# A change to a kernel

A Trainium2 kernel in Tile. Each change is traced through the code before it is run; then its result is given, and at the end why.

## The inputs

From the reference program:

~~~python
D_MODEL = 1024
BATCH = 1
SEQ = 2048
DEPTH = 2
GRID_W = 64
CTX_LEN = 256
D_MIX = D_MODEL
N_GROUPS = 4
GROUP_W = D_MIX // N_GROUPS
HEAD_DIM = 64
NORM_EPS = 1e-6
ROPE_BASE = 10000.0
NEG_INF = -1e30
CONV_W = 4
LRU_BLOCKS = GROUP_W // HEAD_DIM
LRU_BLOCK = GROUP_W // LRU_BLOCKS
LRU_C = 8.0
GDN_HEADS = GROUP_W // HEAD_DIM
GDN_CHUNK = 64
GDN_INV_STEPS = GDN_CHUNK.bit_length() - 2
RET_HEADS = GROUP_W // HEAD_DIM
RET_CHUNK = 64
SWA_HEADS = GROUP_W // HEAD_DIM
SWA_KV_HEADS = 2
SWA_GROUP = SWA_HEADS // SWA_KV_HEADS
SWA_KV_W = SWA_KV_HEADS * HEAD_DIM
WINDOW = 128
SWA_BLOCK = WINDOW
IN_SPLITS = (
    ('lru_x', GROUP_W), ('lru_z', GROUP_W),
    ('gdn_qkv', 3 * GROUP_W), ('gdn_z', GROUP_W), ('gdn_alpha', 2 * GDN_HEADS), ('gdn_beta', 2 * GDN_HEADS),
    ('ret_q', GROUP_W), ('ret_k', GROUP_W), ('ret_v', GROUP_W), ('ret_z', GROUP_W),
    ('swa_q', GROUP_W), ('swa_k', SWA_KV_W), ('swa_v', SWA_KV_W), ('swa_z', GROUP_W),
)
~~~

The reference program's inputs, by name, type and shape:

~~~text
x: float32 [1, 2048, 1024]
c: float32 [1, 1024]
ctx: float32 [1, 256, 1024]
c_ctx: float32 [1024]
w_mod: float32 [2, 1024, 3072]
b_mod: float32 [2, 3072]
pre_norm_g: float32 [2, 1024]
post_norm_g: float32 [2, 1024]
w_in: float32 [2, 1024, 3344]
w_out: float32 [2, 1024, 1024]
lru_conv_w: float32 [2, 4, 256]
lru_conv_b: float32 [2, 256]
lru_w_r: float32 [2, 2, 4, 64, 64]
lru_b_r: float32 [2, 2, 256]
lru_w_i: float32 [2, 2, 4, 64, 64]
lru_b_i: float32 [2, 2, 256]
lru_lambda: float32 [2, 2, 256]
gdn_conv_w: float32 [2, 4, 768]
gdn_a_log: float32 [2, 2, 4]
gdn_dt_bias: float32 [2, 2, 4]
gdn_norm_g: float32 [2, 64]
ret_decay_logit: float32 [2, 2, 4]
swa_sink: float32 [2, 4]
~~~

## The kernel

This version passes the check below. Parts that the changes do not touch are left out, as marked.

~~~python
import concourse.bass as bass
import concourse.tile as tile
from concourse import mybir
F32 = mybir.dt.float32
F32R = mybir.dt.float32r
BF = mybir.dt.bfloat16
F16 = mybir.dt.float16
AF = mybir.ActivationFunctionType
ALU = mybir.AluOpType
AX = mybir.AxisListType
PSUM = bass.MemoryType.PSUM
DRAM = bass.MemoryType.DRAM
D = 1024
KT = 8
NT = 18
NB = 9
NTOK = 2304
# ... lines 18 to 20 left out
W_AB, W_AF, W_B, W_C = 0, 272, 1296, 2320
# ... lines 22 to 29 left out
R_W = 2140
ORDER_B = [1, 0] + list(range(17, 1, -1))
CORDER_B = [3, 2, 1, 0] + list(range(35, 3, -1))
# ... lines 33 to 39 stand in the diff
        self.x, self.ctx, self.cpk, self.w_mod = x, ctx, cpk, w_mod
        self.fpk, self.rpk, self.w_in, self.w_out, self.lru_w = fpk, rpk, w_in, w_out, lru_w
        self.consts, self.rope, self.out = consts, rope, out
# ... lines 43 to 54 stand in the diff
        tc = self.tc
        with tc.tile_pool(name="dram", bufs=1, space=DRAM) as self.dp, \
             tc.tile_pool(name="const", bufs=1) as self.cp, \
# ... lines 58 to 67 stand in the diff
    def weave(self, streams):
        now = 0.0
        live = [[g, 0.0, None] for g in streams]
        while live:
            pick = None
            for st in live:
                if st[2] is not None:
# ... lines 75 to 77 left out
                if st[1] <= now:
                    pick = st
                    break
            if pick is None:
                rest = [st[1] for st in live if st[2] is None]
                assert rest, "streams wait for each other"
# ... lines 84 to 111 left out
    def setup(self):
        nc, cp, dp = self.nc, self.cp, self.dp
        C = self.t(cp, [128, C_W], "C")
        nc.sync.dma_start(C, self.consts)
        self.C = C
        self.id = C[:, C_ID:C_ID + 128]
        self.bfid = self.t(cp, [128, 128], "bfid", BF)
        nc.vector.tensor_copy(self.bfid, self.id)
        self.bfm = self.t(cp, [128, 256], "bfm", BF)
        nc.vector.tensor_copy(self.bfm, C[:, C_ML:C_ML + 256])
        self.id16 = self.t(cp, [128, 128], "id16", F16)
        nc.vector.tensor_copy(self.id16, self.id)
        self.i16 = self.t(cp, [128, 64], "i16", F16)
        nc.vector.tensor_copy(self.i16, C[:, C_I64:C_I64 + 64])
        self.n16 = self.t(cp, [128, 64], "n16", F16)
# ... lines 127 to 134 left out
        self.x1 = self.t(dp, [NTOK, D], "x1")
        self.modd = self.t(dp, [DEPTH, 2, 3 * D], "modd")
# ... lines 137 to 148 left out
        self.law = self.t(dp, [NB, 128, 2, 2, 256], "lawd")
# ... lines 150 to 175 left out
    def mod_scale(self, mp):
        nc = self.nc
        cs = self.t(mp, [128, 16], "cs")
        nc.sync.dma_start(cs, self.cpk)
        th = self.t(mp, [128, 16], "cth")
        nc.scalar.activation(th, cs, AF.Tanh, scale=0.5)
        nc.vector.tensor_scalar(cs, cs, 0.5, None, op0=MULT)
        self.csil = self.t(self.lp, [128, 16], "csil")
        nc.vector.scalar_tensor_tensor(self.csil, th, 1.0, cs, op0=ADD, op1=MULT)
    def mod(self, l, part, mp, bufs):
        nc = self.nc
        n = 2 - part
        ps = self.sc()
        for kt in range(KT):
            wt = self.t(mp, [128, n * 1024], f"wmod{part}", bufs=bufs)
            nc.sync.dma_start(wt, self.w_mod[l, kt * 128:(kt + 1) * 128, part * 2048:part * 2048 + n * 1024])
            for j in range(2 * n):
                nc.tensor.matmul(ps[32 * j:32 * j + 2, :512], self.csil[:, 2 * kt:2 * kt + 2], wt[:, 512 * j:512 * j + 512],
                                 start=kt == 0, stop=kt == KT - 1, tile_position=(0, 32 * j))
            yield 0.9, 6
        row = self.t(mp, [128, 2, 256], "cth2").rearrange("p a n -> p (a n)")
        for j in range(2 * n):
            nc.vector.tensor_copy(row[32 * j:32 * j + 2], ps[32 * j:32 * j + 2, :512])
            nc.sync.dma_start(self.modd[l, :, part * 2048 + 512 * j:part * 2048 + 512 * j + 512], row[32 * j:32 * j + 2])
# ... lines 200 to 216 left out
    def norm_block(self, b, pool):
# ... lines 218 to 237 left out
        for k2 in range(KT // 2):
# ... lines 239 to 243 left out
            h = self.t(pool, [128, 2, 256], "nh", bufs=2)
# ... lines 245 to 262 left out
    def load_w(self, src, off, stage):
        nc = self.nc
        ws = [self.t(self.wp, [128, 2, 1024], "w", F32R, 8) for _ in range(KT)]
        n = 0
        for i in range(2):
            sl = slice(i * 512, i * 512 + 512)
            for kt, w in enumerate(ws):
                pool, tag, bufs = stage[n % len(stage)]
                n += 1
                raw = self.t(pool, [128, 512], tag, bufs=bufs)
                nc.sync.dma_start(raw, src[kt * 128:(kt + 1) * 128, off + i * 512:off + i * 512 + 512])
                nc.scalar.copy(w[:, 0, sl], raw)
                (nc.gpsimd if kt % 2 else nc.vector).tensor_tensor(w[:, 1, sl], raw, w[:, 0, sl].bitcast(F32), op=SUB)
        return ws
    def dense_tok(self, ps, hh, s, ws, c0, n):
        for kt in range(KT):
            sl = slice(s * 128, (s + 1) * 128)
            self.mm(ps, hh[:, 0, kt, sl], ws[kt][:, 0, c0:c0 + n], kt == 0, False)
            self.mm(ps, hh[:, 0, kt, sl], ws[kt][:, 1, c0:c0 + n], False, False)
            self.mm(ps, hh[:, 1, kt, sl], ws[kt][:, 0, c0:c0 + n], False, kt == KT - 1)
# ... lines 283 to 285 left out
    def dense_tok2(self, ps, hh, s, ws):
        sl = slice(s * 128, (s + 1) * 128)
        for kt in range(KT):
            for a, c in ((0, 0), (0, 1), (1, 0)):
                for k in range(2):
                    self.mm(ps[k], hh[:, a, kt, sl], ws[kt][:, c, 512 * k:512 * k + 512], kt == 0 and a + c == 0, kt == KT - 1 and a == 1)
            yield 1.3, 0
    def dense_feat(self, ps, hh, ws, c0):
        for kt in range(KT):
            sl = slice(c0, c0 + 128)
            self.mm(ps, ws[kt][:, 0, sl], hh[:, 0, kt], kt == 0, False)
            self.mm(ps, ws[kt][:, 1, sl], hh[:, 0, kt], False, False)
            self.mm(ps, ws[kt][:, 0, sl], hh[:, 1, kt], False, kt == KT - 1)
# ... lines 299 to 303 left out
        self.nc.vector.scalar_tensor_tensor(dst, tmp, 1.0, src, op0=ADD, op1=MULT)
    def layer(self, l):
        tc = self.tc
# ... lines 307 to 324 stand in the diff
        nc.sync.dma_start(raw, self.w_in[l, :, W_AB:W_AB + 272].rearrange("(k p) n -> p k n", p=128))
        nc.scalar.copy(wt[:, 0], raw)
        nc.vector.tensor_tensor(wt[:, 1], raw, wt[:, 0].bitcast(F32), op=SUB)
        wt = [wt[:, :, kt] for kt in range(KT)]
        wf = self.w
        cw = self.t(pa, [128, 6, 4], "gcw")
        nc.vector.tensor_scalar(cw.rearrange("p f k -> p (f k)"), self.f[:, F_GCW:F_GCW + 24], 0.5, None, op0=MULT)
        self.ab = self.t(self.lp, [128, NT, 16], "ab")
        self.lru_setup(pa)
        self.lprev = None
        self.hh, self.normed, self.dense = {}, -1, -1
        def norms():
            for b in range(NB):
                yield lambda b=b: self.dense >= b - 2
                yield from self.norm_block(b, pa)
        xbs = {}
        def dense():
            for b in range(NB):
                yield lambda b=b: self.normed >= b
                hh = self.hh[b]
                xb = self.t(pa, [128, 8, 272], "xb", bufs=2)
                xbs[b] = xb
                for f2 in range(4):
                    ps = self.pd() if f2 % 2 else self.pg()
                    p3 = ps.rearrange("p (i n) -> p i n", i=2)
                    for i in range(2):
                        f = 2 * f2 + i
                        yield from self.dense_feat(p3[:, i], hh, wf, f * 128)
                    nc.scalar.copy(xb[:, 2 * f2:2 * f2 + 2, 2:258], p3)
                if b <= 1:
                    nc.gpsimd.memset(xb[:, :, 0:2], 0.0)
                else:
                    nc.gpsimd.tensor_copy(xb[:, :, 0:2], xbs[b - 1][:, :, 256:258])
                    nc.gpsimd.tensor_copy(xbs[b - 1][:, :, 258:259], xb[:, :, 2:3])
                if b == 0 or b == NB - 1:
                    nc.gpsimd.memset(xb[:, :, 258:259], 0.0)
                self.dense = b
                for s in range(2):
                    t = 2 * b + s
                    ps = self.pd() if s else self.pg()
                    yield from self.dense_tok(ps[:, :272], hh, s, wt, 0, 272)
                    nc.scalar.copy(self.ab[:, t], ps[:, :16])
                    if t >= 2 or not self.last:
                        th = self.t(pa, [128, 256], "azt")
                        zz = self.t(pa, [128, 256], "azz", bufs=2)
                        self.silu2(zz, th, ps[:, 16:272])
                        nc.sync.dma_start(self.gz[t], zz)
            self.w = self.load_w(self.w_in[l], W_B, [(pa, "nx", 3)] * 3 + [(pa, "nj", 1)] + [(pa, "nh", 2)] * 2)
            with self.tc.high_priority(1000):
                self.gdn_gates(pa)
        def convs():
            for b in range(NB):
                need = b if b in (0, NB - 1) else b + 1
                yield lambda need=need: self.dense >= need
                self.conv_block(b, xbs[b], cw, pa)
                yield from self.lru_block(b, xbs[b], pa)
        self.weave([norms(), convs(), dense()])
    def conv_block(self, b, xb, cw, pa):
        nc = self.nc
        fl = lambda a: a.rearrange("p f n -> p (f n)")
        for f2 in range(3):
            z = self.t(pa, [128, 2, 256], "cz", bufs=2)
            for i in range(2):
                f = 2 * f2 + i
                nc.vector.tensor_scalar(z[:, i], xb[:, f, 0:256], cw[:, f, 0:1], None, op0=MULT)
                for j in range(1, 4):
                    nc.vector.scalar_tensor_tensor(z[:, i], xb[:, f, j:j + 256], cw[:, f, j:j + 1], z[:, i], op0=MULT, op1=ADD)
            th = self.t(pa, [128, 2, 256], "cth2")
            nc.scalar.activation(th, z, AF.Tanh)
            nc.vector.scalar_tensor_tensor(fl(z), fl(th), 1.0, fl(z), op0=ADD, op1=MULT)
            nc.sync.dma_start(self.hg[b, :, 2 * f2:2 * f2 + 2], z)
    def pass_b(self, pp):
# ... lines 397 to 406 stand in the diff
        self.gA = [[self.t(pp, [128, 8, 2, 64], f"gA{i}{j}", F16) for j in range(2)] for i in range(2)]
        self.gfree = list(self.gA)
        self.gYT = self.t(pp, [128, 8, 2, 64], "gYT", F16)
        for Z in self.gA[0] + self.gA[1] + [self.gYT]:
            nc.gpsimd.memset(Z, 0.0)
# ... lines 412 to 418 stand in the diff
                yield lambda i=i: self.taken >= i
                if i % 2 == 0:
                    hh = self.load_h(t // 2)
                if i == NT - 1:
                    pa_, pb_ = self.pd(), self.pd()
                    yield from self.dense_tok2((pa_, pb_), hh, t % 2, wb)
                else:
                    pa_ = self.pd()
                    yield from self.dense_tok(pa_, hh, t % 2, wb, 0, 512)
                    pb_ = self.pd()
                    yield from self.dense_tok(pb_, hh, t % 2, wb, 512, 512)
                rets.append((t, pa_, pb_))
            yield lambda: not self.busy[0]
            self.w = self.load_w(self.w_in[l], W_C, [(pp, tag, 1) for tag in ("law", "gh6", "ggcB", "gF", "gbm")])
        rets = []
        self.taken = 0
        def ret():
            for t in SEQ:
                yield lambda: len(rets) > 0
                steps = self.ret_tile(*rets.pop(0), pp)
                yield from (self.ahead(steps, 1500) if t in SEQ[:3] else steps)
# ... lines 440 to 447 left out
    def ret_setup(self, sp):
        nc, C = self.nc, self.C
# ... lines 450 to 454 left out
        self.rD = self.t(sp, [128, 2, 2, 128], "rD")
        tmp = self.t(sp, [128, 4, 64], "rota").rearrange("p (d a) e -> p d (a e)", d=2)
        for h in range(4):
# ... lines 458 to 460 left out
            nc.vector.tensor_tensor(self.rD[:, h % 2, h // 2], tmp[:, 0], tmp[:, 1], op=ADD)
# ... lines 462 to 471 left out
    def rotate(self, dst, src, n, cos, sin, pool):
        nc = self.nc
        a = self.t(pool, [128, 4, 64], "rota")
        nc.vector.tensor_tensor(a[:, :n], src.rearrange("p (h d) -> p h d", d=64), cos[:, None].to_broadcast([128, n, 64]), op=MULT)
        c = self.t(pool, [128, 4, 2, 32], "rotb")
# ... lines 477 to 479 left out
    def ret_tile(self, t, pa, pb, pp):
        nc = self.nc
        q_on = t >= 2 or not self.last
        qk = self.t(pp, [128, 512], "rqk")
        v = self.t(pp, [128, 256], "rv")
        nc.scalar.copy(v, pb[:, :256])
        if q_on:
            th = self.t(pp, [128, 4, 64], "rota").rearrange("p a b -> p (a b)")
# ... lines 488 to 516 left out
        pt = self.pm()
# ... lines 518 to 567 left out
    def ret_out(self, t, pp):
# ... lines 569 to 574 left out
        o0 = self.t(pp, [128, 256], "roo")
        nc.sync.dma_start(o0, self.Or[t])
        zz = self.t(pp, [128, 256], "roz")
        nc.sync.dma_start(zz, self.rz[t])
        po = self.pm()
        for h in range(4):
            self.mm(po[:, h * 64:(h + 1) * 64], q[:, h * 128:(h + 1) * 128], S[:, h * 64:(h + 1) * 64])
# ... lines 582 to 587 left out
        sq = self.t(pp, [128, 4, 64], "rosq")
# ... lines 589 to 595 left out
        pt = self.pm()
        for i in range(2):
            nc.tensor.transpose(pt[:, i * 128:(i + 1) * 128], o0[:, i * 128:(i + 1) * 128], self.id)
        y = self.t(pp, [128, 2, 128], "roy")
        nc.scalar.copy(y, pt[:, :256].rearrange("p (i n) -> p i n", i=2))
        nc.sync.dma_start(self.yT[t // 2, :, 4:6, s * 128:(s + 1) * 128], y)
        yield 0.22, 0
    def gdn_gates(self, sp):
        nc, C, lp = self.nc, self.C, self.lp
        f = lambda a: a.rearrange("p t u -> p (t u)")
        al = self.t(sp, [128, 18, 8], "gal")
        nc.vector.tensor_tensor(al, self.ab[:, :, 0:8], self.rb[:, None, 0:8].to_broadcast([128, NT, 8]), op=ADD)
        g = self.t(sp, [128, 18, 8], "gg")
        self.softplus(sp, f(g), f(al), 144, "g")
        ea = self.t(sp, [128, 8], "gea")
# ... lines 611 to 616 left out
        ps = self.sc()
        self.mm(ps[:, 0:144], C[:, C_TRIF:C_TRIF + 128], f(g))
        self.mm(ps[:, 144:288], C[:, C_TRIB:C_TRIB + 128], f(g))
        self.mm(ps[:, 288:432], C[:, C_BLK:C_BLK + 128], f(g))
# ... lines 621 to 632 left out
        for c in range(2):
            p2 = ps[:, 512 + 144 * c:656 + 144 * c]
            self.mm(p2, C[:, C_SEL + 128 * c:C_SEL + 128 * c + 128], f(g))
# ... lines 636 to 639 left out
        for lo, n in ((0, 16), (16, 2)):
            pt = pts[:, 32 * lo:32 * lo + 128]
            nc.tensor.transpose(pt[:8 * n, 0:128], f(gc)[:, 8 * lo:8 * (lo + n)], self.id)
            st = self.t(sp, [128, 128], "azz", bufs=2)
# ... lines 644 to 650 stand in the diff
        t8 = lambda tag, dt=F32, bufs=1: self.t(pp, [128, 8, 64], tag, dt, bufs)
        p8 = lambda ps: ps.rearrange("p (u e) -> p u e", e=64)
        yield lambda: not self.busy[0]
        self.busy[0] = 1
        h6 = self.t(pp, [128, 6, 128], "gh6")
        nc.sync.dma_start(h6, self.hg[t // 2, :, :, (t % 2) * 128:(t % 2) * 128 + 128])
        gcB = t8("ggcB")
# ... lines 658 to 665 left out
        sq = t8("gF")
        nc.scalar.activation(sq.rearrange("p u e -> p (u e)"), ptk, AF.Square)
        rs = self.t(pp, [128, 8], "grs", bufs=2)
# ... lines 669 to 677 stand in the diff
        b2 = lambda a: a[:, None].to_broadcast([128, 2, 4, 64])
        sc = lambda a: a[:, t].rearrange("p (d h) -> p d h", d=2)[:, :, :, None].to_broadcast([128, 2, 4, 64])
        ms = lambda m: m[:, :, None].to_broadcast([128, 2, 4, 64])
        d4 = lambda a: a.rearrange("p (d h) i -> p d h i", d=2)
        pt = self.pm()
        for i in range(4):
            nc.tensor.transpose(pt[:, i * 128:(i + 1) * 128], qk[:, i * 128:(i + 1) * 128], self.id)
        qkT = self.t(pp, [128, 512], "gqkT")
        nc.scalar.copy(qkT, pt)
        yield 0.44, 0.8
        F = t8("gF")
        nc.gpsimd.tensor_tensor(F, gcB, self.gc[:, t, :, None].to_broadcast([128, 8, 64]), op=SUB)
        nc.vector.scalar_tensor_tensor(F, F, -1.0, F, op0=MULT, op1=MINO)
        nc.scalar.activation(F, F, AF.Exp)
        bm = t8("gbm")
        nc.gpsimd.tensor_tensor(d4(bm), ms(self.mST), sc(self.bt), op=MULT)
# ... lines 694 to 700 stand in the diff
                r = slice(64 * par, 64 * par + 64)
                for c in range(2):
                    cs = slice(64 * c, 64 * c + 64)
                    kk = qkT[r, 256 + hp * 128 + 64 * c:256 + hp * 128 + 64 * c + 64]
                    self.mm(pg[cs, par, hp * 64:hp * 64 + 64], kk, kk)
                    if out_on:
                        self.mm(pg[cs, par, 128 + hp * 64:128 + hp * 64 + 64], kk, qkT[r, hp * 128 + 64 * c:hp * 128 + 64 * c + 64])
        for par in range(2):
            hv = lambda a: a.rearrange("p (d hp par) i -> p d hp par i", d=2, par=2)[:, :, :, par]
            gsrc = lambda o: pg[:, par, o:o + 128].rearrange("p (hp i) -> p hp i", i=64)[:, None].to_broadcast([128, 2, 2, 64])
            nc.vector.tensor_tensor(hv(F), gsrc(0), hv(F), op=MULT)
            if out_on:
                ka = KA[:, :, :, 1].rearrange("p d (hp par) i -> p d hp par i", par=2)[:, :, :, par]
                nc.vector.tensor_tensor(ka, gsrc(128), hv(FI), op=MULT)
        T = bm
        nc.gpsimd.tensor_tensor(T, bm, F, op=MULT)
# ... lines 717 to 726 left out
        diag(lambda r, c: nc.scalar.copy(Ah[r, :, c], T[r]))
# ... lines 728 to 732 left out
        YT = self.gYT
        diag(lambda r, c: nc.vector.tensor_tensor(YT[r, :, c], Ah[r, :, c], lev(0)[r], op=MULT))
        Y = t8("gY", F16)
        diag(lambda r, c: nc.vector.transpose(Y[r], YT[r, :, c]))
        yield 0, 1.5
        for k in range(1, 6):
            p1 = p8(self.pg())
            for u in range(8):
                self.mm(p1[:, u], st(Ah, u), Y[:, u])
            M = t8("gM", F16)
# ... lines 743 to 745 left out
            for u in range(8):
                self.mm(p2[:, u], st(YT, u), M[:, u])
            if k == 5:
                p3 = p8(self.pg())
                for u in range(8):
                    diag(lambda r, c: self.mm(p3[r, u], M[r, u], YT[r, u, c]))
            Y = t8("gY", F16)
            nc.scalar.copy(Y, p2)
            if k == 5:
                diag(lambda r, c: nc.scalar.copy(YT[r, :, c], p3[r]))
# ... lines 756 to 761 left out
        for u in range(8):
            for A in (Ah, Al):
                self.mm(pr[:, u], st(A, u), Y[:, u], False, u == 7 and A is Al)
        self.gfree.append(slot)
        Rh = t8("gRh", F16)
        nc.scalar.mul(Rh, pr, -1024.0)
        Rl = t8("gRl", F16)
# ... lines 769 to 810 left out
        for x in range(2):
            pm = self.pm().rearrange("p (h n) -> p h n", h=4)
            pc = self.pm()[:, :256].rearrange("p (h n) -> p h n", h=4)
# ... lines 814 to 871 left out
    def gdn_out(self, t, pp):
# ... lines 873 to 896 left out
        pt = self.pm()
# ... lines 898 to 903 left out
    def lru_setup(self, sp):
# ... lines 905 to 907 left out
        self.lW = W
        x = self.t(sp, [128, 4], "lx")
        nc.vector.tensor_scalar(x, self.f[:, F_LAM:F_LAM + 4], -1.0, None, op0=MULT)
        lsp = self.t(sp, [128, 4], "lsp")
        self.softplus(sp, lsp, x, 4, "l")
        self.l4 = self.t(sp, [128, 4], "l4")
        nc.vector.tensor_scalar(self.l4, lsp, 4.0, None, op0=MULT)
        self.l4n = self.t(sp, [128, 4], "l4n")
        nc.vector.tensor_scalar(self.l4n, lsp, -4.0, None, op0=MULT)
        self.lbh = self.t(sp, [128, 8], "lbh")
        nc.vector.tensor_scalar(self.lbh, self.f[:, F_BR:F_BR + 8], 0.5, None, op0=MULT)
    def lru_block(self, b, xb, pp):
        nc = self.nc
        f = self.f
        u = self.t(pp, [128, 2, 256], "lu")
        for ft in range(2):
            nc.scalar.activation(u[:, ft], xb[:, 6 + ft, 0:256], AF.Identity, scale=f[:, F_LCW + 4 * ft:F_LCW + 4 * ft + 1], bias=f[:, F_LCB + ft:F_LCB + ft + 1])
            for j in range(1, 4):
                nc.vector.scalar_tensor_tensor(u[:, ft], xb[:, 6 + ft, j:j + 256], f[:, F_LCW + 4 * ft + j:F_LCW + 4 * ft + j + 1], u[:, ft], op0=MULT, op1=ADD)
        aws, ths = [], []
        for d in range(2):
            th = self.t(pp, [128, 2, 256], "lthr"), self.t(pp, [128, 2, 256], "lthi", bufs=2)
            for ft in range(2):
                ps = self.pm().rearrange("p (a n) -> p a n", a=2)
                for ri in range(2):
                    self.mm(ps[:, ri], self.lW[:, d, ri, ft], u[:, ft])
                    k = 4 * ri + 2 * d + ft
                    nc.scalar.activation(th[ri][:, ft], ps[:, ri], AF.Tanh, scale=0.5, bias=self.lbh[:, k:k + 1])
                yield 0.86, 0.5
            aw = self.t(pp, [128, 2, 2, 256], "law", bufs=2)
            a, w = aw[:, 0], aw[:, 1]
            for ft in range(2):
                k = 2 * d + ft
                nc.scalar.activation(a[:, ft], th[0][:, ft], AF.Exp, scale=self.l4n[:, k:k + 1], bias=self.l4n[:, k:k + 1])
                nc.scalar.activation(w[:, ft], th[0][:, ft], AF.Tanh, scale=self.l4[:, k:k + 1], bias=self.l4[:, k:k + 1])
# ... lines 943 to 953 left out
        for ft in range(2):
            init = 0.0 if self.lprev is None else self.lprev[ft]
# ... lines 956 to 960 left out
        nc.sync.dma_start(self.law[b], aws[1])
    def lru_back(self, b, prev, pp):
        nc = self.nc
        hs = []
        for ft in range(2):
            aw = self.t(pp, [128, 2, 256], "law")
            nc.sync.dma_start(aw, self.law[b, :, :, ft])
            h = aw[:, 1]
            init = 0.0 if prev is None else prev[ft]
# ... lines 970 to 973 left out
            if b > 0 or not self.last:
                hf = self.t(pp, [128, 256], "lhf")
                nc.sync.dma_start(hf, self.hl[b, :, ft])
                nc.gpsimd.tensor_tensor(hf, hf, h, op=ADD)
                nc.sync.dma_start(self.hl[b, :, ft], hf)
        return hs
# ... lines 980 to 988 stand in the diff
            for b in range(NB):
                yield lambda b=b: len(pend) < 3
# ... lines 991 to 993 left out
                for s in range(2):
                    t = 2 * b + s
                    ps = self.pd()
                    if on:
                        yield from self.dense_tok(ps, hh, s, wc, 0, 512)
                    else:
                        yield from self.dense_tok(ps[:, 256:], hh, s, wc, 256, 256)
                    qts.append((yield from self.swa_prep(t, ps, on, pp)))
                if on:
                    p3 = self.pd().rearrange("p (i n) -> p i n", i=2)
                    for i in range(2):
                        yield from self.dense_feat(p3[:, i], hh, wc, 512 + i * 128)
                    th = self.t(pp, [128, 2, 256], "szt")
                    zb = self.t(pp, [128, 2, 256], "szb", bufs=2)
# ... lines 1008 to 1011 left out
                    for i in range(2):
                        yield from self.dense_feat(p3[:, i], hh, wc, 768 + i * 128)
                    th = self.t(pp, [128, 2, 256], "szt")
                    zl = self.t(pp, [128, 2, 256], "szl")
                    self.silu2(zl, th, p3)
                    hs = self.t(pp, [128, 2, 256], "shs")
# ... lines 1018 to 1022 left out
            self.w = self.load_w(self.w_out[l], 0, [(pp, tag, 1) for tag in ("sqs", "szt", "szl", "shs")])
        done = []
        t0 = 2 if self.last else 0
        def swa():
            rest = None
            for t in range(t0, NT):
                yield lambda t=t: done or (pend and (t < 2 or t % 2 == 0 or len(pend) > 1))
                for first, second in self.swa_tile(*pend[0], pp):
                    yield from first
                    if rest:
                        yield from rest
# ... lines 1034 to 1036 left out
            yield from rest
        count = [0]
        seq = [t for t in OUT_SEQ if t >= t0]
        def rets():
            for i, t in enumerate(seq):
                yield lambda: self.rstep >= RSTEP[t] and (count[0] >= i - 2 or done)
                yield from self.ret_out(t, pp)
        def gouts():
            for i, t in enumerate(seq):
                yield lambda: self.cstep >= 2 * RSTEP[t] + 1 and (count[0] >= i - 1 or done)
                yield from self.gdn_out(t, pp)
        self.weave([self.gdn_chain(C_HALF, 36), self.ret_scan(R_HALF, NT), swa(), dense(), rets(), gouts()])
    def swa_prep(self, t, ps, q_on, pp):
        nc = self.nc
        tag = "c" if t < 2 else ""
        self.V[t] = self.t(pp, [128, 128], "sV" + tag, bufs=2 if t < 2 else 5)
        nc.scalar.copy(self.V[t], ps[:, 384:512])
        qk = self.t(pp, [128, 384], "sqk")
        if t < 2:
            if q_on:
                nc.scalar.mul(qk[:, :256], ps[:, :256], 0.125)
            nc.scalar.copy(qk[:, 256:], ps[:, 256:384])
        else:
            rp = self.t(pp, [128, 256], "srope", bufs=2)
            nc.sync.dma_start(rp, self.rope[(t - 2) * 128:(t - 1) * 128, 256:512])
            self.rotate(qk[:, :256], ps[:, :256], 4, rp[:, 0:64], rp[:, 64:128], pp)
            self.rotate(qk[:, 256:], ps[:, 256:384], 2, rp[:, 128:192], rp[:, 192:256], pp)
        f32 = lambda a: a.bitcast(F32)
        k2 = qk[:, 256:].rearrange("p (g e) -> p g e", g=2)
        ks = self.t(pp, [128, 3, 2, 64], "sks", F32R)
        nc.scalar.copy(ks[:, 0:2], k2[:, :, None].to_broadcast([128, 2, 2, 64]))
        nc.vector.tensor_tensor(ks[:, 2], k2, f32(ks[:, 0:2, 0]), op=SUB)
        if q_on:
            q2 = qk[:, :256].rearrange("p (x g e) -> p x g e", x=2, g=2)
            qs = self.t(pp, [128, 2, 4, 64], "sqs", F32R)
            nc.scalar.copy(qs[:, :, 0:4:3], q2)
            nc.vector.tensor_tensor(qs[:, :, 1:3], q2, f32(qs[:, :, 0:4:3]), op=SUB)
        yield 0, 4
# ... lines 1075 to 1081 stand in the diff
        pt = self.pm()
        qf = f32(qs.rearrange("p x b e -> p (x b e)"))
        for i in range(4):
            nc.tensor.transpose(pt[:, i * 128:(i + 1) * 128], qf[:, i * 128:(i + 1) * 128], self.id)
        qT = self.t(pp, [128, 4, 128], "sqT", F32R, 4)
        nc.scalar.copy(qT, pt.rearrange("p (i n) -> p i n", i=4))
        yield 0.44, 0
        return qT
    def swa_tile(self, t, qT, zb, pp):
# ... lines 1091 to 1103 left out
        y = self.t(pp, [128, 2, 128], "sy", bufs=2)
        P, PT = {}, {}
        def first(hh, g):
            h, j = 2 * g + hh, 2 * hh + g
            r = slice(64 * g, 64 * g + 64)
            ps = self.sc()
            for o, k0, n in parts:
# ... lines 1111 to 1117 stand in the diff
            pv = ps[:, 256:256 + nk]
            nc.vector.tensor_reduce(m[:, h:h + 1], pv, axis=AX.X, op=MAXO)
            nc.vector.tensor_scalar(m[:, h:h + 1], m[:, h:h + 1], sk[:, h:h + 1], -1.0, op0=MAXO, op1=MULT)
            p = P[hh, g] = self.t(pp, [128, 640], "sP", bufs=2)
# ... lines 1122 to 1127 left out
        def second(hh, g):
            p = P[hh, g]
            pT = PT[g] = self.t(pp, [128, 640], "sPT", bufs=2)
            for a in range(0, nk, 512):
                w = min(512, nk - a)
                pt = self.pg()
                for i in range(w // 128):
                    nc.tensor.transpose(pt[:, i * 128:(i + 1) * 128], p[:, a + i * 128:a + (i + 1) * 128], self.id)
                nc.scalar.copy(pT[:, a:a + w], pt[:, :w])
# ... lines 1137 to 1140 left out
            for i, kt in enumerate(keys):
                for k in range(2):
                    self.mm(po[64 * k:64 * k + 64], self.V[kt][:, 64 * k:64 * k + 64], PT[k][:, i * 128:(i + 1) * 128], i == 0, i == len(keys) - 1)
# ... lines 1144 to 1146 left out
            yield 1.3, 0
        return [(first(hh, g), second(hh, g)) for hh in range(2) for g in range(2)]
    def pass_d(self, pp):
# ... lines 1150 to 1156 stand in the diff
                yield from self.mod(0, 1, pp, 3)
            pg = self.t(pp, [128, D], "x1t", bufs=2)
            nc.sync.dma_start(pg, self.rpk[l:l + 1, R_POST:R_POST + D].to_broadcast([128, D]))
            bg = self.t(pp, [128, D], "x1t", bufs=2)
            nc.sync.dma_start(bg, self.rpk[l:l + 1, R_BG:R_BG + D].to_broadcast([128, D]))
            for w in range(2):
                nc.sync.dma_start(gp[:, w], self.modd[l, w:w + 1, 2 * D:].to_broadcast([128, D]))
                nc.vector.tensor_tensor(gp[:, w], gp[:, w], bg, op=ADD)
                nc.vector.tensor_tensor(gp[:, w], gp[:, w], pg, op=MULT)
# ... lines 1166 to 1172 stand in the diff
            for b in range(b0, NB):
                yield lambda b=b: outs[0] >= b - b0 - 1
                yT = self.ht()
                yTs[b] = yT
                for k in range(2):
                    sl = slice(4 * k, 4 * k + 4)
                    raw = self.t(pp, [128, 4, 256], "yr", bufs=2)
                    nc.sync.dma_start(raw, self.yT[b, :, sl])
                    nc.scalar.copy(yT[:, 0, sl], raw)
                    for j in range(2):
                        sl = slice(4 * k + 2 * j, 4 * k + 2 * j + 2)
                        (nc.gpsimd if j else nc.vector).tensor_tensor(yT[:, 1, sl], raw[:, 2 * j:2 * j + 2], yT[:, 0, sl].bitcast(F32), op=SUB)
# ... lines 1185 to 1187 left out
        def proj():
            for b in range(b0, NB):
                yield lambda b=b: b in ready
                yT = yTs[b]
                for s in range(2):
                    t = 2 * b + s
                    po = [self.pg() if s else self.pd() for _ in range(2)]
                    yield from self.dense_tok2(po, yT, s, wo)
                    yield lambda: -1 in ready
                    x1 = self.t(pp, [128, D], "x1t", bufs=2)
# ... lines 1198 to 1202 left out
                    self.rstd(rs, rs, 1.0 / D, 1)
                    xo = self.t(pp, [128, D], "xo", bufs=2)
                    r = t * 128
                    if l == 0:
                        nc.sync.dma_start(xo, self.ctx[r:r + 128] if t < 2 else self.x[r - 256:r - 128])
                    else:
                        nc.sync.dma_start(xo, self.x1[r:r + 128])
                    w = 1 if t < 2 else 0
                    for k in range(2):
                        sl = slice(512 * k, 512 * k + 512)
                        nc.vector.scalar_tensor_tensor(x1[:, sl], po[k], rs, gp[:, w, sl], op0=MULT, op1=MULT)
                    nc.gpsimd.tensor_tensor(x1, x1, xo, op=ADD)
                    if last:
                        nc.sync.dma_start(self.out[r - 256:r - 128], x1)
                    else:
# ... lines 1218 to 1224 stand in the diff
    p = np.arange(128)
    C = np.zeros((128, C_W), np.float32)
    same = (p[:, None] // 64) == (p[None, :] // 64)
# ... lines 1228 to 1254 left out
def _rope():
    import numpy as np
    f32 = np.float32
    def freqs(pos, n):
        inv = f32(10000.0) ** (-np.arange(0, n, 2, dtype=f32) / f32(n))
        return pos[:, None] * inv[None, :].astype(f32)
    t = 2048
    row = np.repeat(np.arange(t // 64, dtype=f32), 64)
    col = np.tile(np.arange(64, dtype=f32), t // 64)
    a2 = np.concatenate([freqs(row, 32), freqs(col, 32)], axis=-1).astype(f32)
    a1 = freqs(np.arange(t, dtype=f32), 64).astype(f32)
# ... lines 1266 to 1271 left out
def layout(inputs):
    import numpy as np
    g = {k: np.asarray(v) for k, v in inputs.items()}
    L = DEPTH
    a = {}
    a["x"] = g["x"].reshape(2048, D)
    a["ctx"] = g["ctx"].reshape(256, D)
# ... lines 1279 to 1281 left out
    bm = g["b_mod"].reshape(L, 3, D)
    gcw = g["gdn_conv_w"].reshape(L, 4, 6, 128).transpose(0, 3, 2, 1).reshape(L, 128, 24)
    lcw = g["lru_conv_w"].reshape(L, 4, 2, 128).transpose(0, 3, 2, 1).reshape(L, 128, 8)
    a["fpk"] = np.concatenate([fm(g["pre_norm_g"]), fm(bm[:, 0]), fm(bm[:, 1]), gcw, lcw, fm(g["lru_conv_b"]),
# ... lines 1286 to 1288 left out
    w = g["w_in"]
    sl = lambda o, n: w[:, :, o:o + n]
    perm = lambda v: v.reshape(L, D, 2, 2, 64).transpose(0, 1, 3, 2, 4).reshape(L, D, 256)
    a["w_in"] = np.concatenate([sl(1536, 16), sl(1280, 256), sl(512, 768), sl(0, 256), sl(1552, 1024),
# ... lines 1293 to 1321 left out
~~~

## The check

Each version is built for the chip and then run in the instruction-level simulator with its race detector on. The run must end, and the outputs must be finite and agree with the reference within bounds. A version can fail by a data race, a semaphore race, a deadlock, NaN or inf, wrong values, a read of memory that it has not written, or a refusal by the build. The simulator fills memory that was never written with NaN and refuses most reads of bytes that still belong to an earlier tile. Tile gives a tile its slot at its first write; tiles of one tag take their slots in the order in which the code first writes them, while other ready work may be reordered; a deadlock over slots is found when the kernel is built.

## Change 1, to the kernel above

~~~diff
--- before.py
+++ after.py
@@ -33,7 +33,61 @@
 SEQ = [0, 1] + [t for b in range(1, 5) for t in (2 * b, 2 * b + 1, 19 - 2 * b, 18 - 2 * b)]
 RSTEP = [max(t, ORDER_B.index(t)) for t in range(NT)]
 OUT_SEQ = sorted(range(NT), key=lambda t: RSTEP[t])
+U_N, F_N, G_N = 13120, 4352, 4608
+LAY = {
+    "A": ([("azz", 256, 2), ("azt", 256, 1)] + [("sp_" + c, 144, 1) for c in "ayrsq"] + [("gal", 144, 1), ("gg", 144, 1), ("cth2", 512, 1),
+          ("gcw", 24, 1), ("lbh", 8, 1), ("gea", 8, 1), ("lx", 8, 1), ("lsp", 8, 1), ("l4", 8, 1), ("l4n", 8, 1), ("nss", 8, 2), ("nrs", 8, 2),
+          ("lhl0", 8, 2), ("lhl1", 8, 2), ("", 136, 1), ("xb", 2176, 2), ("cz", 512, 2), ("lthi", 512, 2), ("lu", 512, 1), ("lthr", 512, 1),
+          ("law", 1024, 2), ("lW", 1024, 1)],
+          [("wt", 4352, 1)],
+          [("nx", 1024, 3), ("nj", 512, 1), ("nh", 512, 2)]),
+    "B": ([("gh6", 768, 1), ("ggcB", 512, 1), ("gF", 512, 1), ("gqkT", 512, 1), ("gA10", 512, 1), ("gA11", 512, 1), ("gYT", 512, 1),
+           ("lhf", 256, 1), ("gRh", 256, 1), ("gRl", 256, 1)]
+          + [(f"{n}{w}", k, 1) for w in (1, 2) for n, k in (("gv", 256), ("gqk", 512), ("gKA", 1024))],
+          [("gbm", 512, 1), ("gY", 256, 1), ("gM", 256, 1), ("gv0", 256, 1), ("gqk0", 512, 1), ("gKA0", 1024, 1), ("gA00", 512, 1),
+           ("gA01", 512, 1), ("law", 512, 1)],
+          [("rqk", 512, 1), ("rv", 256, 1), ("rzz", 256, 1), ("rota", 256, 1), ("rotb", 256, 1), ("rdd", 512, 1), ("rrope", 256, 1),
+           ("rqkT", 512, 2), ("ratt", 512, 1), ("ro", 256, 1), ("rD", 512, 1)]),
+    "C": ([("sqk", 384, 1), ("sks", 384, 1), ("srope", 256, 2), ("rota", 256, 1), ("rotb", 256, 1), ("sVc", 128, 2), ("sV", 128, 5),
+           ("sqs", 512, 1), ("szt", 512, 1), ("szl", 512, 1), ("shs", 512, 1), ("roq", 512, 1), ("goq", 512, 1), ("goS", 512, 1),
+           ("roS", 256, 1), ("roo", 256, 1), ("roz", 256, 1), ("rosq", 256, 1), ("goo", 256, 1), ("gosq", 256, 1), ("goz", 256, 1),
+           ("roy", 256, 1), ("goy", 256, 1), ("sy", 256, 2), ("sPT", 640, 2), ("szb", 512, 2), ("sP", 640, 2)],
+          [("sqT", 512, 4), ("skl", 2304, 1)],
+          [("skS", 4608, 1)]),
+    "D0": ([("xo", 1024, 2), ("", 640, 1), ("yr", 1024, 2), ("wmod1", 1024, 3), ("x1t", 1024, 2), ("raw", 512, 4)],
+           [("gp", 2048, 1)],
+           [("wmod0", 2048, 2), ("cth2", 512, 1)]),
+    "D1": ([("xo", 1024, 2), ("", 640, 1), ("yr", 1024, 2), ("x1t", 1024, 2)], [("gp", 2048, 1)], []),
+}
 R_HALF, C_HALF = 8, 16
+class Area:
+    def __init__(self, tiles, spec):
+        self.tiles, self.at, self.tags = tiles, [0] * len(tiles), {}
+        for k, tag, words, bufs in spec:
+            self.put(tag, words, bufs, k)
+    def put(self, tag, words, bufs, k=None):
+        words = (words + 7) // 8 * 8
+        for i in range(len(self.tiles)) if k is None else (k,):
+            if self.at[i] + words * bufs <= self.tiles[i].shape[1]:
+                break
+        else:
+            raise ValueError(f"no space for {tag}")
+        self.tags[tag] = [i, self.at[i], words, bufs, 0]
+        self.at[i] += words * bufs
+    def take(self, shape, tag, dtype, bufs):
+        n = 1
+        for d in shape[1:]:
+            n *= d
+        if dtype in (F16, BF):
+            n //= 2
+        if tag not in self.tags:
+            self.put(tag, n, bufs or 1)
+        i, at, words, b, c = self.tags[tag]
+        assert n <= words and b >= (bufs or 1), tag
+        self.tags[tag][4] = (c + 1) % b
+        v = self.tiles[i][:, at + c * words:at + c * words + n].bitcast(dtype)
+        names = "abcd"[:len(shape) - 1]
+        return v.rearrange(f"p ({' '.join(names)}) -> p {' '.join(names)}", **dict(zip(names[1:], shape[2:]))) if len(names) > 1 else v
 class Net:
     def __init__(self, tc, x, ctx, cpk, w_mod, fpk, rpk, w_in, w_out, lru_w, consts, rope, out, dbg=None):
         self.tc, self.nc = tc, tc.nc
@@ -43,12 +97,11 @@
         self.dbg = dbg or {}
         self.n = 0
     def t(self, pool, shape, tag, dtype=F32, bufs=None):
+        if isinstance(pool, Area):
+            return pool.take(shape, tag, dtype, bufs)
         self.n += 1
         kw = {} if bufs is None else {"bufs": bufs}
         return pool.tile(shape, dtype, name=f"{tag}_{self.n}", tag=tag, **kw)
-    def plan(self, pool, spec):
-        for tag, n, bufs in spec:
-            self.t(pool, [128, n], tag, bufs=bufs)
     def mm(self, out, lhsT, rhs, start=True, stop=True):
         self.nc.tensor.matmul(out, lhsT, rhs, start=start, stop=stop)
     def run(self):
@@ -58,10 +111,13 @@
              tc.tile_pool(name="lay", bufs=1) as self.lp, \
              tc.tile_pool(name="wpool", bufs=1) as self.wp, \
              tc.tile_pool(name="hpool", bufs=1) as self.hp, \
+             tc.tile_pool(name="upool", bufs=1) as up, \
+             tc.tile_pool(name="fpool", bufs=1) as self.fp, \
              tc.tile_pool(name="psd", bufs=2, space=PSUM) as self.psd, \
              tc.tile_pool(name="psg", bufs=2, space=PSUM) as self.psg, \
              tc.tile_pool(name="psc", bufs=1, space=PSUM) as self.psc, \
              tc.tile_pool(name="psm", bufs=2, space=PSUM) as self.psm:
+            self.U = self.t(up, [128, U_N], "U")
             self.setup()
             for l in range(DEPTH):
                 self.layer(l)
@@ -307,18 +363,18 @@
         self.l = l
         self.last = l == DEPTH - 1
         if l == 0:
-            with tc.tile_pool(name="pmod", bufs=1) as pp:
-                self.mod_scale(pp)
-                for _ in self.mod(0, 0, pp, 4):
-                    pass
-                self.w = self.load_w(self.w_in[0], W_AF, [(pp, "raw", 8)])
-        for name, f in (("pa", self.pass_a), ("pb", self.pass_b), ("pc", self.pass_c), ("pdd", self.pass_d)):
-            with tc.tile_pool(name=name, bufs=1, reuse_waits="tile") as pool:
-                self.ph = name[1].upper()
-                f(pool)
+            pp = Area([self.U], [])
+            self.mod_scale(pp)
+            for _ in self.mod(0, 0, pp, 4):
+                pass
+            self.w = self.load_w(self.w_in[0], W_AF, [(pp, "raw", 8)])
+        for name, f in (("A", self.pass_a), ("B", self.pass_b), ("C", self.pass_c), ("D", self.pass_d)):
+            self.ph = name
+            tiles = [self.U, self.t(self.fp, [128, F_N], "F", F32R if name in "AC" else F32),
+                     self.t(self.fp, [128, G_N], "G", F32R if name == "C" else F32)]
+            f(Area(tiles, [(k, *x) for k in range(3) for x in LAY[name + str(l) if name == "D" else name][k]]))
     def pass_a(self, pa):
         nc, l = self.nc, self.l
-        self.plan(pa, [("nx", 1024, 3), ("nj", 512, 1), ("nh", 512, 2), ("wt", 4352, 1), ("azt", 256, 1), ("azz", 256, 2)])
         self.layer_params(l)
         wt = self.t(pa, [128, 2, KT, 272], "wt", F32R)
         raw = self.t(pa, [128, KT, 272], "xb", bufs=2)
@@ -397,10 +453,6 @@
         nc, l = self.nc, self.l
         wb = self.w
         self.gp = pp
-        self.plan(pp, [("rqk", 512, 1), ("rv", 256, 1), ("rzz", 256, 1), ("rota", 256, 1), ("rotb", 256, 1), ("rdd", 512, 1),
-                       ("rrope", 256, 1), ("rqkT", 512, 2), ("ratt", 512, 1), ("ro", 256, 1), ("rD", 512, 1), ("law", 512, 1),
-                       ("lhf", 256, 1), ("gh6", 768, 1), ("ggcB", 512, 1), ("gF", 512, 1), ("gqk", 512, 3), ("gv", 256, 3), ("gqkT", 512, 1),
-                       ("gbm", 512, 1)])
         with self.tc.high_priority(1000):
             self.ret_setup(pp)
         self.tiles, self.kvs = set(), set()
@@ -412,7 +464,7 @@
         def work(w):
             yield 0, 20 * w
             for t in SEQ[w::3]:
-                yield from self.gdn_tile(t)
+                yield from self.gdn_tile(t, w)
         def dense():
             hh = None
             for i, t in enumerate(SEQ):
@@ -644,7 +696,7 @@
             nc.vector.tensor_copy(st[:8 * n], pt[:8 * n, 0:128])
             nc.sync.dma_start(self.gcd[lo:lo + n].rearrange("t u i -> (t u) i"), st[:8 * n])
         self.gc, self.eg, self.ktl, self.nbeg, self.gt, self.bt = gc, eg, kt, nbeg, gt, bt
-    def gdn_tile(self, t):
+    def gdn_tile(self, t, w):
         nc, pp = self.nc, self.gp
         out_on = t >= 2 or not self.last
         u8 = lambda a: a.rearrange("p (u e) -> p u e", e=64)
@@ -669,9 +721,9 @@
         nc.vector.tensor_reduce(rs, sq, axis=AX.X, op=ADD)
         self.rstd(rs, rs, 1.0, 8)
         nc.vector.tensor_scalar(rs[:, 0:4], rs[:, 0:4], 0.125, None, op0=MULT)
-        qk = self.t(pp, [128, 512], "gqk", bufs=3)
+        qk = self.t(pp, [128, 512], f"gqk{w}")
         nc.vector.tensor_tensor(u8(qk), u8(ptk), rs[:, :, None].to_broadcast([128, 8, 64]), op=MULT)
-        v = self.t(pp, [128, 256], "gv", bufs=3)
+        v = self.t(pp, [128, 256], f"gv{w}")
         nc.scalar.copy(v, ptv[:, :256])
         yield 0.66, 5
         q4, k4 = u8(qk[:, :256]), u8(qk[:, 256:])
@@ -694,7 +746,7 @@
         FI = gcB
         if out_on:
             nc.gpsimd.tensor_tensor(d4(FI), d4(F), ms(self.mI), op=MULT)
-        KA = self.t(pp, [128, 2, 4, 2, 64], "gKA", bufs=3)
+        KA = self.t(pp, [128, 2, 4, 2, 64], f"gKA{w}")
         pg = self.sc().rearrange("p (a n) -> p a n", a=2)
         for hp in range(2):
             for par in range(2):
@@ -980,9 +1032,8 @@
     def pass_c(self, pp):
         nc, l = self.nc, self.l
         wc = self.w
-        self.plan(pp, [("sqk", 384, 1), ("sks", 384, 1), ("sqs", 512, 1), ("srope", 256, 2), ("rota", 256, 1), ("rotb", 256, 1),
-                       ("szt", 512, 1), ("szl", 512, 1), ("shs", 512, 1), ("sVc", 128, 2), ("sV", 128, 5)])
-        self.kS = self.t(pp, [128, 3, NTOK], "skS", F32R)
+        self.kS = self.t(pp, [128, 2, NTOK], "skS", F32R)
+        self.kl = self.t(pp, [128, NTOK], "skl", F32R)
         self.V = {}
         pend = []
         def dense():
@@ -1075,7 +1126,8 @@
         pt = self.pm()
         for i in range(3):
             nc.tensor.transpose(pt[:, i * 128:(i + 1) * 128], f32(ks[:, i].rearrange("p a e -> p (a e)")), self.id)
-        nc.scalar.copy(self.kS[:, :, t * 128:(t + 1) * 128], pt[:, :384].rearrange("p (a n) -> p a n", a=3))
+        nc.scalar.copy(self.kS[:, :, t * 128:(t + 1) * 128], pt[:, :256].rearrange("p (a n) -> p a n", a=2))
+        nc.scalar.copy(self.kl[:, t * 128:(t + 1) * 128], pt[:, 256:384])
         yield 0.33, 0
         if not q_on:
             return None
@@ -1111,7 +1163,7 @@
                 self.mm(ps[:, o:o + n], qT[:, j], self.kS[:, g, k0:k0 + n], True, False)
             masks = [(i, kt) for i, kt in enumerate(win) if kt != t]
             for o, k0, n in parts:
-                self.mm(ps[:, o:o + n], qT[r, j], self.kS[r, 2, k0:k0 + n], False, o == 256 or not masks)
+                self.mm(ps[:, o:o + n], qT[r, j], self.kl[r, k0:k0 + n], False, o == 256 or not masks)
             for i, kt in masks:
                 mo = 0 if kt == t - 1 else 128
                 self.mm(ps[:, 512 + 128 * i:640 + 128 * i], self.bfid, self.bfm[:, mo:mo + 128], False, (i, kt) == masks[-1])
@@ -1150,7 +1202,6 @@
         nc, l = self.nc, self.l
         last = self.last
         wo = self.w
-        self.plan(pp, ([("wmod1", 1024, 3), ("wmod0", 2048, 3)] if l == 0 else []) + [("x1t", 1024, 2), ("gp", 2048, 1), ("xo", 1024, 2)])
         gp = self.t(pp, [128, 2, D], "gp")
         def mods():
             if l == 0:
@@ -1166,7 +1217,7 @@
             ready.append(-1)
             if l == 0:
                 for part in range(2):
-                    yield from self.mod(1, part, pp, 3)
+                    yield from self.mod(1, part, pp, 2 + part)
         b0 = 1 if last else 0
         yTs, ready = {}, []
         def loads():
@@ -1218,7 +1269,7 @@
                         nc.sync.dma_start(self.x1[r:r + 128], x1)
                 outs[0] += 1
             if not last:
-                self.w = self.load_w(self.w_in[l + 1], W_AF, [(pp, "raw", 7)])
+                self.w = self.load_w(self.w_in[l + 1], W_AF, [(pp, "wmod1", 3)] * 3 + [(pp, "raw", 4)] * 4)
         self.weave([mods(), loads(), proj()])
 def _consts():
     import numpy as np
~~~

### Trace

1. The diff in order.
 - New constants `U_N, F_N, G_N`, the table `LAY` and the class `Area`, which hands out fixed slices of three tiles and rotates by `(c + 1) % b`.
 - `t()` routes an `Area` to `take`; `plan` is gone.
 - `run` adds pools `upool` and `fpool` and tile `U`.
 - `layer` replaces the pass pools with `Area`s; F and G are new tiles per pass, F32R or F32.
 - Passes A, B, C, D lose their plans.
 - `gdn_tile` takes `w`, with tags `gqk{w}`, `gv{w}`, `gKA{w}`.
 - `skS` splits into `skS` (two planes) and `skl`.
 - `mod(1, part)` asks for `2 + part` buffers.
 - The last `load_w` stages through `wmod1` and `raw`.

2. Space inside the areas, in words.
 - A: U sums to 13056 of 13120 (`xb` 4352, `law` 2048, `lW` 1024, the rest 5632); F is 4352 of 4352; G is 3072 + 512 + 1024 = 4608.
 - B: U is 4608 + 2·1792 = 8192; F is 512+256+256+256+512+1024+512+512+512 = 4352; G comes to 4608.
 - C: U 12672, F 2048 + 2304 = 4352, G 2·2304 = 4608.
 - D0: U 11904, F 2048, G 4096 + 512 = 4608.
 - First area: 16 + 16 + 4·2048 + 512 + 8·512 = 12832.
 All printed tags fit. Tags in left-out lines have 64 words free in A and 448 in C; those cannot be checked here.

3. Total SBUF. The three tiles take (13120 + 4352 + 4608)·4 = 88320 bytes per partition. Pass A's listed slices alone are 88064 bytes, of which 544 are the unnamed pad, so growth against the former pools appears small. The other pools are partly unseen, so the total cannot be formed.

4. Views. `gA00` is [128,8,2,64] F16: n = 1024 // 2 = 512 words, bitcast to 1024 halves, rearranged with b=2, c=64. `gKA` has five dimensions, hence four names, which "abcd" covers. `lsp` needs 4 words of 8. `wmod1` of 1024 words serves a 512-word stage. `assert n <= words and b >= (bufs or 1)` holds for `nx` 3, `xb` 2, `sqT` 4, `sV` 5, `wmod0` 2 and `raw` 4.

5. Matmul dtypes. `wt`, `sqT`, `skS` and `skl` lie in tiles declared F32R in A and C. `sks` and `sqs` are F32R views of U, but TensorE reads them only through `f32(...)` transposes. Operand legality closes for the printed lines.

6. The split of `kS`. Three transposes fill `pt[:, 0:384]`; columns 0:256 go to `kS`, 256:384 to `kl`. The only printed reader of plane 2 becomes `self.kl[r, k0:k0 + n]` on the same partitions as `qT[r, j]`. The writer precedes the reader in the same way as for `kS`.

7. F and G reuse. One slot each; the next pass's tile is first written after every access to the old one in code order, because passes run one after another. No slot cycle follows. G in D1 has no listed user, and nothing needs its slot afterwards.

8. The real change of meaning: a pool tile's write waits for readers even if they come later in code order, whereas a slice of U is ordered by code order alone. Does any stream overwrite a slice before another stream's reads are written? Take `xb` with two slots. `convs` b=1 needs `dense >= 2`; `self.dense = 2` is set after xb(2) is filled. xb(3), which takes slot 1, is first written after two `dense_tok` calls and two `dense_feat` calls. `convs` stands ahead of `dense` in the weave list. `conv_block` has no yield, and `lru_block` reads xb before its first yield, so all reads of xb(1) in `convs` come out in one piece. `lru_block`'s own yields add only about 5.4 (4·(0.86+0.5)). For a middle trip, conv(4) waits for dense 5, with xb(6) far later. The end: conv(7) and conv(8) wait for 8, with no further xb. It closes on the weave's printed order and costs, though lines 75 to 77 and 84 to 111 are unseen.

9. Pass B workers. Each of three `work(w)` generators runs its tiles one after another, so one `gqk{w}`, `gv{w}`, `gKA{w}` suffices: `yield from self.gdn_tile(t, w)` ends before the next. Shared `gh6`, `ggcB`, `gF` start under `busy[0]`. `gbm` is read through `T` up to `nc.scalar.copy(Ah...)` and perhaps beyond. Where `busy` clears is left out. `gYT` was already one fixed tile whose contents depended on code order, so its section must already exclude another worker; `gY` and `gM` lie in that section as far as printed. `ret_tile` has one stream, so the tags that it alone takes follow code order.

10. Pass C. `dense` starts a block at `len(pend) < 3`, so at most 2 + 2 = 4 `sqT` are live, and it has four slots. `sV` has five: block b's second tile overwrites V[2b−4], last needed by tile 2b−3, whose delayed `second` is emitted inside tile 2b−2. Tile 2b−2 is even, so it does not wait for a second entry; `swa()` precedes `dense()` in the list, and the overwrite lies two `dense_tok` of 512 columns later. `szb` for block b replaces that of b−2, later still. `sP` and `sPT` have two slots for a lag of one. The pop itself is left out.

11. Pass D. `wmod1` and `wmod0` are written and consumed by matmuls before each yield, so the new staging through `wmod1` cannot split a pair. `pg` and `bg` occupy both `x1t` slots; `proj` waits on `-1 in ready`, appended after their last read. `yr` and `raw` are consumed in the stretch that writes them.

12. Stages at the end of A: `nx`, `nj`, `nh` are rewritten after `normed >= 8`. In the end of B, `yield lambda: not self.busy[0]` guards `gh6`, `ggcB`, `gF`, `gbm`. The staged `law` copies contain no yield.

13. Weighing: no printed line gives a certain fault. The riskiest accesses are `xb` and `sV`, where order now rests on the weave; `yield lambda need=need: self.dense >= need`, with the stream order, closes the first. Residual doubt lies in unseen buffer tags and where `busy` clears. The forecast is a pass.

Verdict before the run: it passes the check (chance of passing: 66 in 100).

### Result

The version passed the check.

## Why change 1 passed

A near version was refused by the build:

~~~text
ValueError: no space for raw
  line 326, in load_w: raw = self.t(pool, [128, 512], tag, bufs=bufs)
  line 99, in t: return pool.take(shape, tag, dtype, bufs)
  line 82, in take: self.put(tag, n, bufs or 1)
  line 72, in put: raise ValueError(f"no space for {tag}")
~~~

From that version to this one (the hunks that bear on the fault; 4 others are left out):

~~~diff
--- before.py
+++ after.py
@@ -34,26 +34,28 @@
 RSTEP = [max(t, ORDER_B.index(t)) for t in range(NT)]
 OUT_SEQ = sorted(range(NT), key=lambda t: RSTEP[t])
-U_N, F_N, G_N = 10816, 4352, 6912
+U_N, F_N, G_N = 13120, 4352, 4608
 LAY = {
-    "A": ([("cz", 512, 2), ("lthi", 512, 2), ("lu", 512, 1), ("xb", 2176, 2), ("lthr", 512, 1), ("law", 1024, 2), ("lW", 1024, 1)],
+    "A": ([("azz", 256, 2), ("azt", 256, 1)] + [("sp_" + c, 144, 1) for c in "ayrsq"] + [("gal", 144, 1), ("gg", 144, 1), ("cth2", 512, 1),
+          ("gcw", 24, 1), ("lbh", 8, 1), ("gea", 8, 1), ("lx", 8, 1), ("lsp", 8, 1), ("l4", 8, 1), ("l4n", 8, 1), ("nss", 8, 2), ("nrs", 8, 2),
+          ("lhl0", 8, 2), ("lhl1", 8, 2), ("", 136, 1), ("xb", 2176, 2), ("cz", 512, 2), ("lthi", 512, 2), ("lu", 512, 1), ("lthr", 512, 1),
+          ("law", 1024, 2), ("lW", 1024, 1)],
           [("wt", 4352, 1)],
-          [("nx", 1024, 3), ("nj", 512, 1), ("nh", 512, 2), ("azz", 256, 2), ("azt", 256, 1)] + [("sp_" + c, 144, 1) for c in "ayrsq"]
-          + [("gal", 144, 1), ("gg", 144, 1), ("cth2", 512, 1)]),
-    "B": ([("gA10", 512, 1), ("gA11", 512, 1), ("gYT", 512, 1), ("lhf", 256, 1), ("gRh", 256, 1), ("gRl", 256, 1)]
+          [("nx", 1024, 3), ("nj", 512, 1), ("nh", 512, 2)]),
+    "B": ([("gh6", 768, 1), ("ggcB", 512, 1), ("gF", 512, 1), ("gqkT", 512, 1), ("gA10", 512, 1), ("gA11", 512, 1), ("gYT", 512, 1),
+           ("lhf", 256, 1), ("gRh", 256, 1), ("gRl", 256, 1)]
           + [(f"{n}{w}", k, 1) for w in (1, 2) for n, k in (("gv", 256), ("gqk", 512), ("gKA", 1024))],
           [("gbm", 512, 1), ("gY", 256, 1), ("gM", 256, 1), ("gv0", 256, 1), ("gqk0", 512, 1), ("gKA0", 1024, 1), ("gA00", 512, 1),
            ("gA01", 512, 1), ("law", 512, 1)],
           [("rqk", 512, 1), ("rv", 256, 1), ("rzz", 256, 1), ("rota", 256, 1), ("rotb", 256, 1), ("rdd", 512, 1), ("rrope", 256, 1),
-           ("rqkT", 512, 2), ("ratt", 512, 1), ("ro", 256, 1), ("rD", 512, 1), ("gh6", 768, 1), ("ggcB", 512, 1), ("gF", 512, 1),
-           ("gqkT", 512, 1)]),
+           ("rqkT", 512, 2), ("ratt", 512, 1), ("ro", 256, 1), ("rD", 512, 1)]),
     "C": ([("sqk", 384, 1), ("sks", 384, 1), ("srope", 256, 2), ("rota", 256, 1), ("rotb", 256, 1), ("sVc", 128, 2), ("sV", 128, 5),
            ("sqs", 512, 1), ("szt", 512, 1), ("szl", 512, 1), ("shs", 512, 1), ("roq", 512, 1), ("goq", 512, 1), ("goS", 512, 1),
            ("roS", 256, 1), ("roo", 256, 1), ("roz", 256, 1), ("rosq", 256, 1), ("goo", 256, 1), ("gosq", 256, 1), ("goz", 256, 1),
-           ("roy", 256, 1), ("goy", 256, 1), ("sy", 256, 2), ("sPT", 640, 2)],
-          [("sqT", 512, 4), ("szb", 512, 2), ("sP", 640, 2)],
-          [("skS", 6912, 1)]),
-    "D0": ([("xo", 1024, 2), ("", 640, 1), ("yr", 1024, 2), ("wmod1", 1024, 3), ("x1t", 1024, 2)],
-           [("gp", 2048, 1), ("raw", 512, 4)],
-           [("wmod0", 2048, 3), ("cth2", 512, 1)]),
+           ("roy", 256, 1), ("goy", 256, 1), ("sy", 256, 2), ("sPT", 640, 2), ("szb", 512, 2), ("sP", 640, 2)],
+          [("sqT", 512, 4), ("skl", 2304, 1)],
+          [("skS", 4608, 1)]),
+    "D0": ([("xo", 1024, 2), ("", 640, 1), ("yr", 1024, 2), ("wmod1", 1024, 3), ("x1t", 1024, 2), ("raw", 512, 4)],
+           [("gp", 2048, 1)],
+           [("wmod0", 2048, 2), ("cth2", 512, 1)]),
     "D1": ([("xo", 1024, 2), ("", 640, 1), ("yr", 1024, 2), ("x1t", 1024, 2)], [("gp", 2048, 1)], []),
 }
~~~

The place where the near version ran out of space is the first area of layer 0, `pp = Area([self.U], [])`. It has only U and no table, so `take` calls `put` for every new tag. `cs` and `cth` need 16 words each, `wmod0` with four buffers 8192, `cth2` 512, together 8736. `load_w(self.w_in[0], W_AF, [(pp, "raw", 8)])` adds 8 · 512 = 4096, which gives 12832.

`U_N, F_N, G_N = 13120, 4352, 4608` leaves 288 words. In the near version U had 10816, so `raw` ran over by 2016 words and `put` raised `no space for raw`. The message does not name the caller, but `raw` stands in D0's table in both versions, where `put` is not reached from `take`; only this first area fits.

The sum of the three tiles is 22080 words in both versions, so 2304 words moved from G to U. Hunk 1 moves listed tags to match, and each printed area still fits.

The deciding rule is in the code: the test against `self.tiles[i].shape[1]` in `put`. Slice reuse such as `xb` rests on code order, with `self.dense >= need` in `convs`. That the chip runs it correctly is not run.

The trace in hindsight. Step 2 decided it: its last sum, 12832 words for the first area, is the one that the near version's 10816 could not hold. Its other sums recount correctly.

Step 8 has a false detail: "xb(3), which takes slot 1". `raw` in `pass_a` takes slot 0 of `xb` first, so xb(0) and xb(2) take slot 1, and xb(1) and xb(3) slot 0. The pair xb(1), xb(3) still shares a slot, so its conclusion stands.

Steps 2, 3, 8, 9 and 10 lean on left-out lines: unseen tags, the other pools, the weave, where `busy` clears, the pop. The pass settles those doubts for the simulator.

To carry over. When tile pools are replaced by a fixed area with its own space test, add up every area made from it, including a setup area without a table whose tags are placed on first use, against the size of the tile behind it.
